# A change to a kernel

A Trainium2 kernel in raw Bass. Each change is traced through the code before it is run; then its result is given, and at the end why.

## The inputs

From the reference program:

~~~python
D_MODEL = 1024
BATCH = 1
SEQ = 1024
DEPTH = 2
CHUNK = 64
Q_BLOCK = 128
HEAD_DIM = 64
ROT_DIM = HEAD_DIM // 4
ROPE_THETA = 500000.0
EPS = 1e-6
N_FOX_HEADS = 8
N_DSA_HEADS = 8
N_IDX_HEADS = 8
IDX_DIM = 64
TOPK_MAX = 256
FOX_W = N_FOX_HEADS * HEAD_DIM
DSA_W = N_DSA_HEADS * HEAD_DIM
EVEN_SIZES = (FOX_W, FOX_W, FOX_W, N_FOX_HEADS,
              DSA_W, HEAD_DIM, HEAD_DIM,
              N_IDX_HEADS * IDX_DIM, IDX_DIM, N_IDX_HEADS)
EVEN_IN = FOX_W * 3 + N_FOX_HEADS + DSA_W + 2 * HEAD_DIM + N_IDX_HEADS * IDX_DIM + IDX_DIM + N_IDX_HEADS
EVEN_MIX = FOX_W + DSA_W
N_SWA_HEADS = 16
N_SWA_KV = 2
WINDOW = 128
WINDOW_CHUNKS = WINDOW // CHUNK
ODD_SIZES = (N_SWA_HEADS * HEAD_DIM, N_SWA_KV * HEAD_DIM, N_SWA_KV * HEAD_DIM)
ODD_IN = N_SWA_HEADS * HEAD_DIM + 2 * N_SWA_KV * HEAD_DIM
ODD_MIX = N_SWA_HEADS * HEAD_DIM
D_FF = 2816
CONV_W = 3
N_EVEN = (DEPTH + 1) // 2
N_ODD = DEPTH // 2
kernel_name = 'hybrid_fox_dsa_swa_convffn'
F32 = jnp.float32
def setup_inputs(seed: int = 0) -> dict:
    key = jax.random.key(seed)
    ks = jax.random.split(key, 16)
    n = jax.random.normal
    x = n(ks[0], (BATCH, SEQ, D_MODEL), F32)
    positions = (jax.random.randint(ks[1], (BATCH, 1), 0, 4096)
                 + jnp.arange(SEQ)[None, :]).astype(jnp.int32)
    norm_gains = 1.0 + 0.05 * n(ks[2], (DEPTH, 4, D_MODEL), F32)
    even_w_in = n(ks[3], (N_EVEN, D_MODEL, EVEN_IN), F32) * D_MODEL ** -0.5
    even_b_forget = 3.0 + 0.5 * n(ks[4], (N_EVEN, N_FOX_HEADS), F32)
    even_w_out = n(ks[5], (N_EVEN, EVEN_MIX, D_MODEL), F32) * EVEN_MIX ** -0.5
    odd_w_qkv = n(ks[6], (N_ODD, D_MODEL, ODD_IN), F32) * D_MODEL ** -0.5
    odd_sinks = 0.5 * n(ks[7], (N_ODD, N_SWA_HEADS), F32)
    odd_w_out = n(ks[8], (N_ODD, ODD_MIX, D_MODEL), F32) * ODD_MIX ** -0.5
    ffn_w_in = n(ks[9], (DEPTH, D_MODEL, 2 * D_FF), F32) * D_MODEL ** -0.5
    ffn_conv_w = n(ks[10], (DEPTH, CONV_W, 2 * D_FF), F32) * CONV_W ** -0.5
    ffn_conv_b = 0.01 * n(ks[11], (DEPTH, 2 * D_FF), F32)
    ffn_w_out = n(ks[12], (DEPTH, D_FF, D_MODEL), F32) * D_FF ** -0.5
    return {'x': x, 'positions': positions, 'norm_gains': norm_gains,
            'even_w_in': even_w_in, 'even_b_forget': even_b_forget, 'even_w_out': even_w_out,
            'odd_w_qkv': odd_w_qkv, 'odd_sinks': odd_sinks, 'odd_w_out': odd_w_out,
            'ffn_w_in': ffn_w_in, 'ffn_conv_w': ffn_conv_w, 'ffn_conv_b': ffn_conv_b,
            'ffn_w_out': ffn_w_out}
def setup_inputs(seed=0):
    import zlib
    import numpy as np
    out = dict(_drawn_inputs(seed))
    spreads = {}
    factors = {'odd_sinks': 8.0, 'ffn_conv_b': 4.343}
    for name, (base, spread) in spreads.items():
        noise = np.random.default_rng([zlib.crc32(name.encode()), seed]).standard_normal(out[name].shape)
        drawn = base * np.exp(spread * noise) if base else spread * noise
        out[name] = __import__('jax').numpy.asarray(drawn.astype(out[name].dtype))
    for name, factor in factors.items():
        out[name] = (out[name] * factor).astype(out[name].dtype)
    return out
~~~

## The kernel

This version passes the check below. Parts that the changes do not touch are left out, as marked.

~~~python
from contextlib import ExitStack
from itertools import accumulate
import numpy as np
import concourse.bass as bass
from concourse import mybir
F32 = mybir.dt.float32
F32R = mybir.dt.float32r
BF16 = mybir.dt.bfloat16
I32 = mybir.dt.int32
U32 = mybir.dt.uint32
ALU = mybir.AluOpType
ACT = mybir.ActivationFunctionType
AX = mybir.AxisListType
P = 128
T = 1024
D = 1024
KT = D // P
TB = T // P
HALF = 512
# ... lines 20 to 34 left out
K_FREQ, K_EPS, K_ONE, K_NROW, K_BIT, K_END = 768, 769, 770, 771, 780, 812
# ... lines 36 to 68 left out
    def sem(self, name):
        Stage.used.append(self.nc.alloc_semaphore(f"{self.name}_{name}"))
        return Stage.used[-1]
# ... lines 72 to 82 left out
def three_passes(pe, outs, w_hi, w_lo, x_hi, x_lo, first, last, onto=False):
# ... lines 84 to 99 left out
def swap_halves(sp, dst, src, landed):
    for base in (0, HD):
        for r in range(2):
            to, of = base + ROT // 2 * r, base + ROT // 2 * (1 - r)
            sp.dma_start(dst[to:to + ROT // 2, :], src[of:of + ROT // 2, :]).then_inc(landed, 16)
# ... lines 105 to 156 left out
def setup_stage(nc, block, g, x, positions, norm_gains, conv_w, conv_b, b_forget, consts, gain, act, fw):
    with Stage(nc, "setup") as st:
# ... lines 159 to 169 left out
        const_in, x_in, small_in, pos_in = st.sem("const_in"), [st.sem(f"x_in{b}") for b in range(TB)], st.sem("small_in"), st.sem("pos_in")
        gain_in = st.sem("gain_in")
# ... lines 172 to 177 left out
        def _(sp):
            xv = x[0].rearrange("(b p) d -> p b d", p=P)
            for b in range(TB):
                sp.dma_start(xin[:, b, :], xv[:, b, :]).then_inc(x_in[b], 16)
# ... lines 182 to 202 left out
        def _(sc):
            sc.dma_start(grow[:], gain.partition_broadcast(P)).then_inc(gain_in, 16)
# ... lines 205 to 211 left out
            def root(b):
                sc.wait_ge(x_in[b], 16)
                if b:
                    sc.wait_ge(sq_done, b)
                sc.activation(junk[:], xin[:, b, :], ACT.Square, accum_out=ss[:, b:b + 1]).then_inc(sq_done, 1)
                sc.wait_ge(sq_done, b + 1)
                sc.activation(std[:, b:b + 1], ss[:, b:b + 1], ACT.Sqrt, bias=g.const[:, K_EPS:K_EPS + 1],
                              scale=1.0 / D).then_inc(std_done, 1)
# ... lines 220 to 260 left out
        def _(dve):
# ... lines 262 to 266 left out
            def angles():
# ... lines 268 to 275 left out
                c2 = float(np.float32(np.round((two_pi - c1) * 2 ** 21) / 2 ** 21))
                c3 = two_pi - c1 - c2
                src = ang
                for c in (c1, c2, c3):
                    link(dve.scalar_tensor_tensor(out=red[:], in0=kturn[:], scalar=float(-c), in1=src[:],
                                                  op0=ALU.mult, op1=ALU.add))
                    src = red
# ... lines 283 to 291 left out
            dve.wait_ge(gain_in, 16)
# ... lines 293 to 321 left out
def even_front_stage(nc, block, g, fw, act, fqk, dq, fv, kk, dv, iw, isc, packs, select, rounds, pre, heads):
    N_KEY, N_MISC, N_IQ, N_FQK, N_DQ, N_FV = fw.N_KEY, fw.N_MISC, fw.N_IQ, fw.N_FQK, fw.N_DQ, fw.N_FV
    ROPED = [N_KEY] + [N_IQ + i for i in range(4)] + [N_DQ + i for i in range(4)]
# ... lines 325 to 344 left out
    with Stage(nc, "front") as st:
# ... lines 346 to 356 left out
        H = [slice(h * HALF, (h + 1) * HALF) for h in range(2)]
# ... lines 358 to 541 left out
        def _(pe):
# ... lines 543 to 607 left out
            values_lo(0, slice(0, 2)).then_inc(fv_done, 1)
            values_lo(1, slice(0, 4)).then_inc(fv_done, 1)
            for b in range(2, TB):
# ... lines 611 to 613 left out
                values_lo(b, slice(0, 4)).then_inc(fv_done, 1)
        @block.vector
        def _(dve):
# ... lines 617 to 619 left out
            def rope_part(n, part):
                r, dst, turned = ROPED.index(n) + 1, dest(n), turned_buffer(n)
                if part == 0:
                    dve.wait_ge(swapped[(r - 1) % 2], 64 * ((r - 1) // 2 + 1))
                    dve.tensor_tensor(dst, dst, g.cos[:], ALU.mult).then_inc(cos_done, 1)
                elif part == 1:
                    dve.tensor_tensor(turned, turned, g.sin[:], ALU.mult).then_inc(sin_done, 1)
                else:
                    dve.wait_ge(cos_done, r)
                    dve.wait_ge(sin_done, r)
                    dve.tensor_tensor(dst, dst, turned, ALU.add).then_inc(rope_done, 1)
# ... lines 631 to 707 left out
KB = 1024
class OddFront:
    N_KEY, N_Q, N_V, N_ALL = 0, 1, 9, 10
    ROPED = list(range(9))
    COLUMN = [C_OK] + [C_OQ + P * i for i in range(8)] + [C_OV]
    PAIRS, ROWS = 4, 8
# ... lines 714 to 723 left out
        self.x_src, self.x_mid, self.gains, self.ps = x_src, x_mid, gains, ps
        self.x_in, self.x_out, self.gain_in = x_in, x_out, gain_in
        self.sq1, self.iv1, self.sq2, self.iv2 = sq1, iv1, sq2, iv2
        self.mixed, self.summed, self.h_ready = mixed, summed, h_ready
        def at(nm, shape, dt, offset):
            return nc.alloc_sbuf_tensor_at(f"odd_{nm}", shape, dt, offset=offset)
# ... lines 730 to 755 left out
        self.g1, self.g2 = at("g1", [P, D], F32, fm_at), at("g2", [P, D], F32, fm_at + 4 * KB)
# ... lines 757 to 767 left out
        self.S, self.TR = ([ps[i][:, HALF * h:HALF * h + HALF] for h in range(2)] for i in (0, 1))
# ... lines 769 to 821 left out
    def sync(self, sp, load_up):
# ... lines 823 to 847 left out
        sp.dma_start(self.g1[:], self.gains[0].partition_broadcast(P)).then_inc(self.gain_in, 16)
        sp.dma_start(self.g2[:], self.gains[1].partition_broadcast(P)).then_inc(self.gain_in, 16)
        rows = self.x_src.rearrange("(b p) d -> b p d", p=P)
        for b in range(TB):
            if b == 0:
                sp.wait_ge(self.rope_done, len(self.ROPED))
            else:
                sp.wait_ge(self.x_out[(b - 1) % 2], 16 * ((b - 1) // 2 + 1))
                sp.wait_ge(self.h_ready, b)
            sp.dma_start(self.x[:], rows[b]).then_inc(self.x_in[b % 2], 16)
# ... lines 858 to 860 left out
    def scalar(self, sc, split_w):
# ... lines 862 to 921 left out
        def first(b):
# ... lines 923 to 926 left out
            if b >= self.BY_POOL:
                sc.wait_ge(self.sq1, b + 1)
                sc.activation(self.var[0][:, b:b + 1], self.ss[0][:, b:b + 1], ACT.Sqrt, bias=self.g.const[:, K_EPS:K_EPS + 1],
                              scale=1.0 / D).then_inc(self.root1, 1)
        def second(b):
            sc.wait_ge(self.summed, b + 1)
            sc.dma_start(self.x_mid.rearrange("(b p) d -> b p d", p=P)[b], self.x[:]).then_inc(self.x_out[b % 2], 16)
            sc.wait_ge(self.sq1, b + 1)
            sc.activation(self.junk[:], self.x[:], ACT.Square, accum_out=self.ss[1][:, b:b + 1]).then_inc(self.sq2, 1)
            if b >= self.BY_POOL:
                sc.wait_ge(self.sq2, b + 1)
                sc.activation(self.var[1][:, b:b + 1], self.ss[1][:, b:b + 1], ACT.Sqrt, bias=self.g.const[:, K_EPS:K_EPS + 1],
                              scale=1.0 / D).then_inc(self.root2, 1)
# ... lines 940 to 1013 left out
    def tensor(self, pe):
        N_KEY, N_V, N_Q, N_ALL, NG = self.N_KEY, self.N_V, self.N_Q, self.N_ALL, self.NG
        act, ident = self.act, self.g.const[:, K_ID:K_ID + P]
        H = [slice(h * HALF, (h + 1) * HALF) for h in range(2)]
# ... lines 1018 to 1127 left out
    def vector(self, dve, up_lo):
        N_KEY, N_V, N_Q, N_ALL, NG, g = self.N_KEY, self.N_V, self.N_Q, self.N_ALL, self.NG, self.g
        def rope(n):
            i = self.ROPED.index(n)
            r, dst, turned = i + 1, self.dest(n)[:], self.swap[i % 2][:]
            dve.wait_ge(self.swapped[i % 2], 64 * (i // 2 + 1))
            dve.tensor_tensor(dst, dst, g.cos[:], ALU.mult).then_inc(self.cos_done, 1)
# ... lines 1135 to 1137 left out
            dve.tensor_tensor(dst, dst, turned, ALU.add).then_inc(self.rope_done, 1)
# ... lines 1139 to 1189 left out
        def first(b):
            if b == 0:
                dve.wait_ge(self.gain_in, 32)
# ... lines 1193 to 1199 left out
            dve.wait_ge(self.x_in[b % 2], 16 * (b // 2 + 1))
# ... lines 1201 to 1429 left out
        def at(nm, shape, dt, offset):
            return nc.alloc_sbuf_tensor_at(f"pre_{nm}", shape, dt, offset=offset)
# ... lines 1432 to 1438 left out
def causal_stage(nc, block, g, ps, heads, dsa_keys, spare, steps, select, rounds, pre):
    parts = [(n, c, min(x["nk"], c + HALF)) for n, x in enumerate(steps) for c in range(0, x["nk"], HALF)]
    N, NPARTS = len(steps), len(parts)
    first = [next(j for j, p in enumerate(parts) if p[0] == n) for n in range(N)]
    last = [j - 1 for j in first[1:]] + [NPARTS - 1]
    RING, TURNS, AHEAD, EXP_AHEAD, NP, ROWS, GRP = 4, 2, 6, 4, 6, 8, 4
# ... lines 1445 to 1451 left out
    with Stage(nc, "mix") as st:
        banks = [x[:, c:c + HALF] for x in ps for c in (0, HALF)]
        TR, O, S = banks[0:TURNS], banks[TURNS:TURNS + 2], banks[TURNS + 2:TURNS + 2 + RING]
# ... lines 1455 to 1483 left out
        def pack_head_hi(act, h, what):
            x, r, k = heads[h]
            own, other = halves(r)
            if what == "own":
                act.wait_ge(S_ready, last[TB * (h - 1) - 1] + 1)
# ... lines 1489 to 1491 left out
            else:
                act.wait_ge(S_ready, last[TB * (h - 1) - 1] + 1)
# ... lines 1494 to 1528 left out
        def _(sp):
            sp.wait_ge(pre.fv_done, TB)
            for h in range(1, NH):
                if h >= 2:
                    sp.wait_ge(S_taken, last[TB * (h - 1) - 1] + 1)
# ... lines 1534 to 1551 left out
        def _(pe):
            def scores(j):
# ... lines 1554 to 1564 left out
                if j >= RING:
                    pe.wait_ge(S_taken, j - RING + 1)
# ... lines 1567 to 1605 left out
        def _(act):
            def exp(n):
                nk = steps[n]["nk"]
                act.wait_ge(S_taken, last[n] + 1)
                act.activation(prob[:, n % NP, 0:nk], prob[:, n % NP, 0:nk], ACT.Exp,
                               bias=low[:, n % ROWS, last[n] - first[n]:last[n] - first[n] + 1], scale=-1.0).then_inc(exp_done, 1)
# ... lines 1612 to 1634 left out
        def _(dve):
            def bias_max(j):
                n, c, e = parts[j]
                i = j - first[n]
                dve.wait_ge(S_ready, j + 1)
                if n >= NP and i == 0:
                    dve.wait_ge(T_ready, last[n - NP] + 1)
# ... lines 1642 to 1647 left out
                dve.tensor_tensor_reduce(prob[:, n % NP, c:e], S[j % RING][:, 0:e - c], bias(n, c, e), -0.125,
                                         low[:, n % ROWS, i - 1:i] if i else BIG, ALU.add, ALU.min,
                                         low[:, n % ROWS, i:i + 1]).then_inc(S_taken, 1)
            def copy(j):
                n, c, e = parts[j]
# ... lines 1653 to 1656 left out
            def normalise(grp):
                x, r = steps[grp * GRP], grp * GRP % ROWS
                dve.wait_ge(summed, last[grp * GRP + GRP - 1] + 1)
# ... lines 1660 to 1667 left out
            for j in range(NPARTS + AHEAD + BEHIND + 1):
# ... lines 1669 to 1675 left out
                while groups < N // GRP and last[groups * GRP + GRP - 1] + AHEAD + BEHIND <= j:
# ... lines 1677 to 1679 left out
def act_halves(nc, name, offset):
    act = Halves(*([nc.alloc_sbuf_tensor_at(f"{name}_{p}{h}", [P, KT, HALF], F32R, offset=offset + 32 * KB * h + 16 * KB * i)
                    for h in range(2)] for i, p in enumerate(("hi", "lo"))))
    act.offset = offset
    return act
def trunk_stage(nc, g, name, layer, act, w_mix, mix_rows, w_in, w_out, gains, x_src, x_mid, x_dst, onward, ps, odd_mixer=None, ahead=None, heads=None):
    PLAIN = 3
    NT_UP = 2 * PLAIN
    NS = FT - PLAIN
    NP = 7 * NS
    A11, S2, S1, S3, A12, S4, A22 = range(7)
    DT = FT // 2
    NQ = 7 * DT
    P1, P7, P6, P4, P5, P2, P3 = range(7)
    WHOLE = 5
# ... lines 1695 to 1699 left out
    def at(nm, shape, dt, offset):
        t = nc.alloc_sbuf_tensor_at(f"{name}_{nm}", shape, dt, offset=offset)
        size = int(np.prod(shape[1:])) * (2 if dt == BF16 else 4)
        ends[0] = max(ends[0], offset + size)
        return t
    if odd_mixer:
        G, SMALL, RING, Y, RAW = base, base + 90 * KB, base + 90 * KB + 512, base + 114 * KB + 512, base + 122 * KB + 512
        odd_input, act = act, act_halves(nc, "odd_act", base + 130 * KB + 512)
    else:
        RING, RAW, Y, G = base, base + 24 * KB, base + 32 * KB, base + 40 * KB
        SMALL = base + 128 * KB
    HALF_OF = act.offset
    whi = [at(f"whi{i}", [P, KT, P], F32R, RING + 8 * KB * i) for i in range(3)]
    wlo = [at(f"wlo{i}", [P, KT, P], F32R, RING + 8 * KB * i + 4 * KB) for i in range(3)]
    y = {x: at(f"y_{x}", [P, T], F32, Y + 4 * KB * i) for i, x in enumerate("gv")}
# ... lines 1715 to 1717 left out
    for i in (1, 2, 3):
        t_hi[i], t_lo[i] = (at(f"t{i}_{part}", [P, QUARTER, HALF], F32R, G + 16 * KB * (i - 1) + 8 * KB * j) for j, part in enumerate(("hi", "lo")))
        t_raw[i] = at(f"t{i}_raw", [P, QUARTER, HALF], F32, G + 16 * KB * (i - 1) + 8 * KB)
    t_hi[4], t_lo[4] = act.hi[1][:, 0:QUARTER, :], act.lo[1][:, 0:QUARTER, :]
    sums_of_x = [at(f"xsum{i}", [P, HALF], F32, G + a * KB) for i, a in enumerate((82, 84, 86, 76))]
    t4_sum = at("t4_sum", [P, QUARTER, HALF], F32, G + 68 * KB)
    raw_pair = [{x: at(f"raw_{x}", [P, KT, P], F32, G + 48 * KB + 4 * KB * i) for i, x in enumerate("gv")}, None]
    w_slots = [G + 56 * KB, G + 60 * KB] + [RING + 8 * KB * (c % 3) + 4 * KB * i for c in range(NT_UP - 3, NT_UP) for i in range(2)]
    NW, NB = len(w_slots), 8
    s_hi = [at(f"s_hi{i}", [P, QUARTER, P], F32R, a) for i, a in enumerate(w_slots)]
    s_lo = [at(f"s_lo{i}", [P, QUARTER, P], F32R, a + 2 * KB) for i, a in enumerate(w_slots)]
    w_sum = [at(f"w_sum{i}", [P, QUARTER, P], F32, G + 64 * KB + 2 * KB * i) for i in range(2)]
    up = {x: at(f"up_{x}", [P, T], F32, G + 68 * KB + 4 * KB * i) for i, x in enumerate("gv")}
    merged = at("merged", [P, HALF], F32, G + 76 * KB)
    gate_out = at("gate_out", [P, T], F32, G + 78 * KB)
    ss1, std1, inv1, ss2, std2, inv2 = (at(n, [P, 2 * TB], F32, SMALL + 64 * i)
                                        for i, n in enumerate(("ss1", "std1", "inv1", "ss2", "std2", "inv2")))
    mhi = at("mhi", [P, KT, D], F32R, G)
    mlo = at("mlo", [P, KT, D], F32R, G + 32 * KB)
    class Norm:
        def __init__(self, nm, rows, ring, th):
            self.g1, self.g2 = at(f"g1{nm}", [P, D], F32, rows), at(f"g2{nm}", [P, D], F32, rows + 4 * KB)
            self.x = [at(f"x{i}{nm}", [P, D], F32, ring + 4 * KB * i) for i in range(2)]
            self.junk = at(f"junk{nm}", [P, D], BF16, ring + 8 * KB)
            self.h = [at(f"h{i}{nm}", [P, D], F32, th + 4 * KB * i) for i in range(2)]
# ... lines 1743 to 1748 stand in the diff
    a_ring = [[at(f"a{part}{i}", [P, HALF], F32R, unit(u) + 2 * KB * j) for j, part in enumerate(("hi", "lo"))] for i, u in enumerate(A_AT)]
    b_ring = [[at(f"b{part}{i}", [P, HALF], F32R, unit(u) + 2 * KB * j) for j, part in enumerate(("hi", "lo"))] for i, u in enumerate(B_AT)]
    b_far = [[at(f"b{part}f{i}", [P, HALF], F32R, G + 66 * KB + 4 * KB * i + 2 * KB * j) for j, part in enumerate(("hi", "lo"))] for i in range(5)]
    b_end = [at(f"b{part}e", [P, HALF], F32R, G + 40 * KB + 2 * KB * j) for j, part in enumerate(("hi", "lo"))]
    b_last = [b_ring[(P3 * DT + j) % 3] for j in range(3)] + [a_ring[(P2 * DT + 8 + j) % 3] for j in range(2)] + b_far + [b_end]
    NR = 4
    raw_ring = [at(f"draw{i}", [P, HALF], F32, RAW + 2 * KB * i) for i in range(NR)]
    a11, a21, a22, a12 = quarters = [at(f"a{x}", [P, DT, HALF], F32, G + 22 * KB * i) for i, x in enumerate(("11", "21", "22", "12"))]
    s4_lo, s4_hi = (at(f"s4_{x}", [P, DT, HALF], F32R, G + a * KB) for a, x in ((0, "lo"), (44, "hi")))
    wt = at("wt", [P, DT, HALF], F32, R)
    c2 = at("c2", [P, TB // 2, D], F32, R + 32 * KB)
    c11 = at("c11", [P, TB // 2, HALF], F32, Y)
# ... lines 1761 to 1767 left out
    H = [slice(h * HALF, (h + 1) * HALF) for h in range(2)]
# ... lines 1769 to 1773 left out
    rows_of = lambda t: t.rearrange("(b p) d -> b p d", p=P)
    ident = g.const[:, K_ID:K_ID + P]
    with Stage(nc, name) as st:
        st.sb("arena", [P, (194 * KB + 512 if odd_mixer else 129 * KB) // 4])
        raw_in = [st.sem(f"raw_in{i}") for i in range(2 if odd_mixer else 4)]
        gain_in = [st.sem(f"gain_in{i}") for i in range(2)]
        x_in, x_out = [st.sem(f"x_in{i}") for i in range(2)], [st.sem(f"x_out{i}") for i in range(2)]
# ... lines 1781 to 1796 left out
        s_hi_done, s_lo_done, product_done = st.sem("s_hi_done"), st.sem("s_lo_done"), st.sem("product_done")
        first_done, merge_done, part_done, third_done, c11_done, c12_done, c21_done, c22_done = (
            st.sem(x) for x in ("first_done", "merge_done", "part_done", "third_done", "c11_done", "c12_done", "c21_done", "c22_done"))
        gated_out, gated_in, far_in = st.sem("gated_out"), [st.sem(f"gated_in{i}") for i in range(4)], [st.sem(f"far_in{i}") for i in range(4)]
        row_in, wt_in = [st.sem(f"row_in{i}") for i in range(NR)], [st.sem(f"wt_in{i}") for i in range(4)]
        a_hi, a_lo, b_hi, b_lo, s4_hi_done, s4_lo_done = (st.sem(x) for x in ("a_hi", "a_lo", "b_hi", "b_lo", "s4_hi", "s4_lo"))
        sum_done = st.sem("sum_done")
# ... lines 1804 to 1810 stand in the diff
                                     sq1, iv1, sq2, iv2, mixed, summed, h_ready)
        FIRST_STEPS = in_order("heads0 heads1 mix0 mix1 heads2 heads3 mix2 heads4 heads5 mix3 heads6 heads7 mix4 mix5 mix6 mix7")
        heads_bank = lambda b: ps[2 + b % 2].rearrange("p (k c) -> p k c", k=KT)
        last_in = lambda n, ring: n + (NP - 1 - n) // ring * ring
        slot_free = lambda u: last_in(2 + u, NW) + 1
        MIXES = 0 if odd else TB
        if ahead:
            next_in, next_hi, next_lo = [st.sem(f"next_in{i}") for i in range(2)], st.sem("next_hi"), st.sem("next_lo")
            next_raw = [at(f"next_raw{i}", [P, KT, P], F32, unit(2 + i)) for i in range(2)]
            next_w = [[at(f"next_{part}{i}", [P, KT, P], F32R, unit(u + j)) for i, u in enumerate((0, 4))] for j, part in enumerate(("hi", "lo"))]
# ... lines 1821 to 1823 left out
        def ps_bank(i):
            return ps[i // 2][:, H[i % 2]]
        def out_bank(p, b):
            return ps_bank(out_bank_index(p, b))
# ... lines 1828 to 1833 left out
        def a_slot(q):
            p, j = divmod(q, DT)
            return (s4_hi[:, j, :], s4_lo[:, j, :]) if p == P3 else [t[:] for t in a_ring[q % 3]]
        def b_slot(q):
            p, j = divmod(q, DT)
            return [t[:] for t in (b_last[j] if p == P3 else b_ring[q % 3])]
# ... lines 1840 to 1853 left out
        def wait_slot(eng, q, part):
            if q < 3:
                eng.wait_ge(product_done, slot_free((A_AT if part == "a" else B_AT)[q]))
            else:
                eng.wait_ge(step_done, q - 2)
        def steps_of(n):
            return n * DT
        sum_at = {}
        for q in range(-1, steps_of(P3)):
# ... lines 1863 to 1869 left out
        def out_bank_index(p, b):
            return (X_AT if p in (P1, P6, P5, P3) else Y_AT)[b]
        def out_h_of(b):
            return c2[:, b, :] if b < TB // 2 else n_out.h[b % 4][:]
# ... lines 1874 to 1888 left out
        with nc.Block() as block:
            @block.sync
            def _(sp):
                def load_gains(i, norm, first, second):
                    sp.dma_start(norm.g1[:], first.partition_broadcast(P)).then_inc(gain_in[i], 16)
                    if second is not None:
                        sp.dma_start(norm.g2[:], second.partition_broadcast(P)).then_inc(gain_in[i], 16)
                def load_x(n):
                    if n >= 2:
                        sp.wait_ge(x_out[n % 2], 16 * (n // 2))
                    if 2 <= n < TB + 2:
                        sp.wait_ge(h_ready, n - 1 if not odd or n < TB else TB)
                    elif n >= TB + 2 and onward:
                        sp.wait_ge(out_h, n - TB - 1)
                    src = rows_of(x_src if n < TB else x_mid)[n % TB]
                    sp.dma_start((n_mid if n < TB else n_out).x[n % 2][:], src).then_inc(x_in[n % 2], 16)
# ... lines 1905 to 1913 left out
                def load_pair(r):
# ... lines 1915 to 1918 left out
                    for j, x in enumerate("gv"):
# ... lines 1920 to 1926 left out
                def load_row(q):
# ... lines 1928 to 1930 left out
                    else:
                        sp.wait_ge(b_lo, q - NR + 1)
                    r = j if p in (P1, P7, P6) else DT + j
                    c = H[0] if p in (P2, P1, P6, P4) else H[1]
                    sp.dma_start(raw_ring[q % NR][:], wo[r * P:(r + 1) * P, c]).then_inc(row_in[q % NR], 16)
                def load_wt(j):
# ... lines 1937 to 1940 left out
                    sp.dma_start(wt[:, j, :], wo[(DT + j) * P:(DT + j + 1) * P, H[1]]).then_inc(wt_in[j % 4], 16)
                def load_quarter(i):
# ... lines 1943 to 1956 left out
                    sp.dma_start(quarters[x][:, j, :], gated_dram[f, :, H[h]]).then_inc(sems[u % 4], 16)
                def mix_loads():
                    for k in range(KT):
                        if k >= 4:
                            sp.wait_ge(mlo_done, k - 3)
                        for i, r in enumerate(mix_rows(k)):
# ... lines 1963 to 2000 left out
                for q in range(NR, NQ):
# ... lines 2002 to 2013 left out
                        load_quarter(3 * DT + q - 24)
                    for n, at_step in ((2, steps_of(P2) + 10), (3, steps_of(P3) + 3)):
                        if q == at_step:
                            load_x(TB + n)
                    if q == steps_of(P2) + 2:
                        sp.wait_ge(a_lo, steps_of(P5) + DT)
# ... lines 2020 to 2026 stand in the diff
                        sp.dma_start(next_raw[i][:], w.rearrange("(k p) c -> p k c", p=P)[:, :, columns[i]:columns[i] + P]).then_inc(next_in[i], 16)
                    load_x(n)
            @block.scalar
            def _(sc):
                def first(n, src):
                    sc.wait_ge(mix_ready, n + 1)
                    sc.activation(n_mid.junk[:], src[:], ACT.Square, accum_out=ss1[:, n:n + 1]).then_inc(sq1, 1)
                    sc.wait_ge(sq1, n + 1)
                    sc.activation(std1[:, n:n + 1], ss1[:, n:n + 1], ACT.Sqrt, bias=g.const[:, K_EPS:K_EPS + 1],
                                  scale=1.0 / D).then_inc(rt1, 1)
                def store_x(n):
                    sc.wait_ge(summed, n + 1)
                    sc.dma_start(rows_of(x_mid)[n], n_mid.x[n % 2][:]).then_inc(x_out[n % 2], 16)
                def second(n):
# ... lines 2041 to 2043 left out
                    sc.activation(std2[:, n:n + 1], ss2[:, n:n + 1], ACT.Sqrt, bias=g.const[:, K_EPS:K_EPS + 1],
                                  scale=1.0 / D).then_inc(rt2, 1)
                def split_h(n, src):
                    sc.wait_ge(turned, n + 1)
                    sc.activation(act.block(act.hi, n), src[:].rearrange("p (k c) -> p k c", k=KT), ACT.Copy).then_inc(hi_done, 1)
# ... lines 2049 to 2053 left out
                def step_hi(q):
                    p, j = divmod(q, DT)
                    if p < P3:
# ... lines 2057 to 2070 left out
                    if p in (P2, P1, P3):
# ... lines 2072 to 2080 left out
                    if p < P3 or j < 5:
                        wait_slot(sc, q, "b")
                    elif j < 10:
                        sc.wait_ge(a_lo, min(steps_of(P2) + 2 * (j - 5) + 2, steps_of(P3)))
                    sc.activation(b_slot(q)[0], b_source(q), ACT.Copy).then_inc(b_hi, 1)
                    if p in (P5, P2) and (q - steps_of(P5)) % 2 == 0:
                        n = (q - steps_of(P5)) // 2
                        sc.wait_ge(sum_done, sum_at["s4", n])
                        sc.wait_ge(a_lo, steps_of(P4) + DT)
                        sc.activation(s4_hi[:, n, :], a11[:, n, :], ACT.Copy).then_inc(s4_hi_done, 1)
                def keep(p, b):
                    sc.wait_ge(step_done, steps_of(p + 1))
                    dst, kept = {P1: (c11[:, b, :], p1_kept), P7: (c2[:, b, H[1]], p7_kept), P6: (c2[:, b, H[0]], u2_kept)}[p]
                    sc.activation(dst, out_bank(p, b), ACT.Copy).then_inc(kept, 1)
                def part_square(b):
                    sc.wait_ge(o11_done, b + 1)
                    sc.activation(n_out.junk[:, H[0]], c11[:, b, :], ACT.Square, accum_out=ss1[:, b:b + 1]).then_inc(part_sq, 1)
                    sc.wait_ge(part_sq, b + 1)
                def out_first(b):
                    n = TB + b
                    if b == 0:
                        sc.wait_ge(a_lo, steps_of(P5) + DT)
                    if b < TB // 2:
                        sc.wait_ge(o21_done, b + 1)
                        sc.wait_ge(o22_done, b + 1)
                        src, shift = c2[:, b, :], g.const[:, K_EPS:K_EPS + 1]
                    else:
                        sc.wait_ge(o12_done, b - TB // 2 + 1)
                        sc.wait_ge(part_ready, 1)
                        src, shift = out_bank(P3, b - TB // 2), std1[:, b - TB // 2:b - TB // 2 + 1]
                    sc.activation(n_out.junk[:] if b < TB // 2 else n_out.junk[:, H[0]], src, ACT.Square, accum_out=ss1[:, n:n + 1]).then_inc(out_sq1, 1)
                    sc.wait_ge(out_sq1, b + 1)
# ... lines 2113 to 2118 stand in the diff
                        return
                    sc.activation(n_out.junk[:], n_out.x[n % 2][:], ACT.Square, accum_out=ss2[:, n:n + 1]).then_inc(out_sq2, 1)
                    sc.wait_ge(out_sq2, b + 1)
                    sc.activation(std2[:, n:n + 1], ss2[:, n:n + 1], ACT.Sqrt, bias=g.const[:, K_EPS:K_EPS + 1],
                                  scale=1.0 / D).then_inc(out_rt2, 1)
                def out_split(b):
                    if not onward:
# ... lines 2126 to 2152 left out
                def tap_last(x, i):
                    if i < PLAIN:
                        u = 2 * i + "gv".index(x)
                        sc.wait_ge(tile_done, u + 1)
                        src = ps[u % 4]
                    else:
                        for part in (c11_done, c12_done) if x == "g" else (c21_done, c22_done):
                            sc.wait_ge(part, i - PLAIN + 1)
                        src = up[x]
                    if i:
                        sc.wait_ge(gate_done, i)
                    sc.activation(y[x][:], src[:], ACT.Identity, bias=biasw(x, i), scale=tapw(x, 2, i)).then_inc(tap2[x], 1)
# ... lines 2165 to 2167 left out
                def token_sums_hi(k):
                    for j, i in enumerate((1, 3, 2)):
# ... lines 2170 to 2183 left out
                def first_product(r):
# ... lines 2185 to 2187 left out
                    sc.activation(up["g"][:, H[0]], bank(7 * r + A11), ACT.Copy).then_inc(first_done, 1)
# ... lines 2189 to 2237 left out
                for q in range(5, steps_of(P2)):
                    step_hi(q)
                    for p in (P1, P7, P6):
                        if 0 <= q - steps_of(p + 1) - 2 < TB // 2:
                            keep(p, q - steps_of(p + 1) - 2)
                for what, b in LAST_STEPS:
                    if what == "step":
                        step_hi(steps_of(P2) + b)
# ... lines 2246 to 2249 left out
                    elif what == "second":
                        out_second(b)
                    elif what == "split":
                        out_split(b)
                    elif what == "next" and ahead:
                        sc.wait_ge(next_in[b], 16)
# ... lines 2256 to 2262 stand in the diff
                    pool.wait_ge(whi_done, u + 1)
                    pool.tensor_tensor(wlo[u % 3][:], raw_up[u % 2][:], whi[u % 3][:].bitcast(F32), ALU.subtract).then_inc(up_lo, 1)
                def s_lo_part(m):
                    r, q = divmod(m, 7)
                    pool.wait_ge(s_hi_done, m + 1)
                    pool.tensor_tensor(s_lo[m % NW][:], weight_of(r, q), s_hi[m % NW][:].bitcast(F32), ALU.subtract).then_inc(s_lo_done, 1)
# ... lines 2269 to 2275 left out
                for i in range(2):
                    pool.wait_ge(x_out[i], 16 * TB // 2)
# ... lines 2278 to 2288 left out
                for q in range(BY_POOL):
# ... lines 2290 to 2292 left out
                    pool.tensor_tensor(b_slot(q)[1], b_source(q), b_slot(q)[0].bitcast(F32), ALU.subtract).then_inc(b_lo, 1)
# ... lines 2294 to 2299 left out
            def _(pe):
                def turn(n, dst):
                    pe.wait_ge(h_ready, n + 1)
                    for k in range(KT):
                        mm = pe.transpose(dst[:, k * P:(k + 1) * P], n_mid.h[n % 2][:, k * P:(k + 1) * P], ident)
                    mm.then_inc(turned, 1)
                def up_half(u, h, between=None):
                    for k in range(KT):
                        if between is not None and k == KT // 2:
                            between()
                        mm = three_passes(pe, [ps[u % 4][:, H[h]]], whi[u % 3][:, k, :], wlo[u % 3][:, k, :],
                                          [act.hi[h][:, k, :]], [act.lo[h][:, k, :]], k == 0, k == KT - 1)
                    return mm
                def up_tile(u):
# ... lines 2314 to 2320 left out
                    for k in range(KT):
                        mm = three_passes(pe, [ps[u % 4][:, h] for h in H], whi[u % 3][:, k, :], wlo[u % 3][:, k, :],
# ... lines 2323 to 2356 left out
                def block_step(q, b):
                    p, j = divmod(q, DT)
                    (hi, lo), (w_hi, w_lo) = a_slot(q), b_slot(q)
                    tok = slice(b * P, (b + 1) * P)
                    if j == 0:
                        wait_out_bank(p, b)
                    return three_passes(pe, [out_bank(p, b)], hi[:, tok], lo[:, tok], [w_hi], [w_lo], j == 0 and p in (P2, P1, P7), j == DT - 1, onto=p in (P6, P4, P5, P3))
                def wait_step(q):
                    p, j = divmod(q, DT)
                    if p < P3:
# ... lines 2367 to 2369 left out
                    pe.wait_ge(b_lo, q + 1)
                def out_turn(b):
                    if not onward:
                        return
                    pe.wait_ge(out_h, b + 1)
                    for i in range(2 * b, 2 * b + 2):
# ... lines 2376 to 2378 left out
                        for k in range(4):
                            c = (4 * (i % 2) + k) * P
                            mm = pe.transpose(turn_bank(i)[:, k * P:(k + 1) * P], out_h_of(b)[:, c:c + P], ident)
# ... lines 2382 to 2453 left out
                for q in range(steps_of(P3) + WHOLE):
# ... lines 2455 to 2457 left out
                    mm.then_inc(step_done, 1)
                for b in range(TB // 2):
# ... lines 2460 to 2464 left out
                    mm.then_inc(o12_done, 1)
                out_turn(TB // 2)
                for i in range(2 if ahead else 0):
# ... lines 2468 to 2470 left out
                    else:
                        pe.wait_ge(out_mixed, TB // 2 + 1)
# ... lines 2473 to 2481 left out
            def _(dve):
                def mix(n, src):
                    if n == 0:
                        dve.wait_ge(gain_in[0], 32)
                    dve.wait_ge(rt1, n + 1)
                    dve.reciprocal(inv1[:, n:n + 1], std1[:, n:n + 1]).then_inc(iv1, 1)
# ... lines 2488 to 2492 left out
                def add(n):
                    dve.wait_ge(mixed, n + 1)
                    dve.wait_ge(x_in[n % 2], 16 * (n // 2 + 1))
# ... lines 2496 to 2508 left out
                def taps(x, i):
                    src = ps[(2 * i + "gv".index(x)) % 4] if i < PLAIN else up[x]
# ... lines 2511 to 2522 left out
                def x_sums(k):
                    for j, (h, row) in enumerate(((0, k), (1, k), (1, QUARTER + k), (0, QUARTER + k))):
# ... lines 2525 to 2528 left out
                def token_sums(k):
# ... lines 2530 to 2542 left out
                    for j, i in enumerate((1, 3, 2)):
# ... lines 2544 to 2556 left out
                def merge(r):
                    dve.wait_ge(first_done, r + 1)
                    dve.wait_ge(product_done, 7 * r + S2 + 1)
                    dve.tensor_tensor(merged[:], up["g"][:, H[0]], bank(7 * r + S2), ALU.add).then_inc(merge_done, 1)
                    dve.wait_ge(merge_done, r + 1)
                    dve.wait_ge(product_done, 7 * r + S1 + 1)
                    dve.tensor_tensor(up["g"][:, H[1]], merged[:], bank(7 * r + S1), ALU.add).then_inc(part_done, 1)
                def last_corner(r):
                    dve.wait_ge(part_done, r + 1)
                    dve.wait_ge(product_done, 7 * r + S3 + 1)
                    dve.tensor_tensor(up["v"][:, H[1]], up["g"][:, H[1]], bank(7 * r + S3), ALU.add).then_inc(c22_done, 1)
                    dve.tensor_tensor(up["v"][:, H[0]], merged[:], bank(7 * r + S3), ALU.add).then_inc(third_done, 1)
                def first_corner(r):
                    dve.wait_ge(product_done, 7 * r + A12 + 1)
                    dve.tensor_tensor(up["g"][:, H[0]], up["g"][:, H[0]], bank(7 * r + A12), ALU.add).then_inc(c11_done, 1)
                def upper_corner(r):
                    dve.wait_ge(product_done, 7 * r + S4 + 1)
                    dve.wait_ge(c22_done, r + 1)
                    dve.tensor_tensor(up["g"][:, H[1]], up["g"][:, H[1]], bank(7 * r + S4), ALU.add).then_inc(c12_done, 1)
                def lower_corner(r):
                    dve.wait_ge(product_done, 7 * r + A22 + 1)
                    dve.wait_ge(third_done, r + 1)
                    dve.tensor_tensor(up["v"][:, H[0]], up["v"][:, H[0]], bank(7 * r + A22), ALU.add).then_inc(c21_done, 1)
                def step_sums(q):
                    if q >= NQ:
# ... lines 2582 to 2597 left out
                def later_sums(q):
# ... lines 2599 to 2610 left out
                    elif p in (P5, P2) and (q - steps_of(P5)) % 2 == 0:
                        n = (q - steps_of(P5)) // 2
                        dve.wait_ge(s4_hi_done, n + 1)
                        dve.tensor_tensor(s4_lo[:, n, :], a11[:, n, :], s4_hi[:, n, :].bitcast(F32), ALU.subtract).then_inc(s4_lo_done, 1)
                def step_lo(q):
                    p, j = divmod(q, DT)
                    step_sums(q + 1)
                    if p < P3:
# ... lines 2619 to 2623 left out
                    dve.tensor_tensor(lo, b_source(q), hi.bitcast(F32), ALU.subtract).then_inc(b_lo, 1)
                    for n in range(LATE_FROM[q], LATE_FROM[q + 1]) if q < DT else (q,):
                        later_sums(n)
                def out11(b):
                    dve.wait_ge(p1_kept, b + 1)
                    dve.wait_ge(step_done, steps_of(P2 + 1))
                    dve.tensor_tensor(c11[:, b, :], c11[:, b, :], out_bank(P2, b), ALU.add).then_inc(o11_done, 1)
                def out21(b):
                    dve.wait_ge(u2_kept, b + 1)
                    dve.wait_ge(step_done, steps_of(P4 + 1))
                    dve.tensor_tensor(c2[:, b, H[0]], c2[:, b, H[0]], out_bank(P4, b), ALU.add).then_inc(o21_done, 1)
                def out22(b):
                    dve.wait_ge(p7_kept, b + 1)
                    dve.wait_ge(step_done, steps_of(P5 + 1))
                    dve.tensor_tensor(c2[:, b, H[1]], c2[:, b, H[1]], out_bank(P5, b), ALU.add).then_inc(o22_done, 1)
# ... lines 2639 to 2667 stand in the diff
                        return
                    dve.wait_ge(out_rt2, b + 1)
                    dve.reciprocal(inv2[:, n:n + 1], std2[:, n:n + 1]).then_inc(out_iv2, 1)
                    dve.wait_ge(out_iv2, b + 1)
                    dve.scalar_tensor_tensor(out=out_h_of(b), in0=n_out.x[n % 2][:], scalar=inv2[:, n:n + 1], in1=n_out.g2[:],
                                             op0=ALU.mult, op1=ALU.mult).then_inc(out_h, 1)
                def out_split(b):
                    if not onward:
# ... lines 2676 to 2708 left out
                for i in range(2):
                    dve.wait_ge(x_out[i], 16 * TB // 2)
# ... lines 2711 to 2742 left out
                dve.wait_ge(b_lo, BY_POOL)
# ... lines 2744 to 2747 left out
                for q in range(5, steps_of(P2)):
                    step_lo(q)
                    if 0 <= q - steps_of(P4 + 1) - 2 < TB // 2:
                        out21(q - steps_of(P4 + 1) - 2)
                for what, b in LAST_STEPS:
                    if what == "step":
                        step_lo(steps_of(P2) + b)
# ... lines 2755 to 2760 left out
                    elif what == "mix":
                        out_mix(b)
                    elif what == "add":
                        out_add(b)
# ... lines 2765 to 2769 left out
def build(nc, x, positions, norm_gains, even_w_in, even_b_forget, even_w_out, odd_w_qkv, odd_sinks, odd_w_out,
# ... lines 2771 to 2775 left out
    with Stage(nc, "main") as st:
# ... lines 2777 to 2784 left out
        x_mid = nc.dram_tensor("x_mid", [T, D], F32).ap()
# ... lines 2786 to 2854 left out
~~~

## The check

Each version is built for the chip and then run in the instruction-level simulator with its race detector on. The run must end, and the outputs must be finite and agree with the reference within bounds. A version can fail by a data race, a semaphore race, a deadlock, NaN or inf, wrong values, a read of memory that it has not written, or a refusal by the build. The simulator fills memory that was never written with NaN and refuses most reads of bytes that still belong to an earlier tile. The race detector takes semaphore waits and drains, with what follows from them, as order. Queue order serves between TensorE's matmuls and transposes, except in the row-tile case below; on another engine it does not order a compute instruction's write after an earlier compute instruction's read, whatever the distance. It also counts as data races, when nothing orders them, two engines on one PSUM bank and 32-partition quadrant, reads included; two matmuls from different row tiles of one tiling mode into one bank and quadrant; and two Pool instructions in which different Q7 cores both read or both write the same 16 partitions, the cores being counted from each operand's start partition. A wait on an engine's compute instruction covers its earlier compute instructions. Most reads of SBUF or PSUM bytes last written under another tensor's name are refused, padding included.

## Change 1, to the kernel above

~~~diff
--- before.py
+++ after.py
@@ -1743,6 +1743,7 @@
     R = HALF_OF
     n_mid = Norm("m", G + 64 * KB, G + 72 * KB, Y)
     n_out = Norm("o", G + 22 * KB, G + 30 * KB, RAW)
+    last_x = None if onward else at("x_last", [P, D], F32, RING + 4 * KB)
     n_out.h += [at(f"h{i}o", [P, D], F32, G + 4 * KB * (i - 2)) for i in (2, 3)]
     unit = lambda u: RING + 4 * KB * u
     A_AT, B_AT = (3, 5, 1), (4, 0, 2)
@@ -1804,7 +1805,9 @@
         step_done, p1_kept, p7_kept, u2_kept = (st.sem(x) for x in ("step_done", "p1_kept", "p7_kept", "u2_kept"))
         o11_done, o21_done, o22_done, o12_done = (st.sem(x) for x in ("o11_done", "o21_done", "o22_done", "o12_done"))
         part_sq, part_ready = st.sem("part_sq"), st.sem("part_ready")
+        tail_in, tail_out = (None, None) if onward else (st.sem("tail_in"), st.sem("tail_out"))
         out_sq1, out_rt1, out_iv1, out_mixed, out_summed = (st.sem(f"out_{x}") for x in ("sq1", "rt1", "iv1", "mixed", "summed"))
+        out_gained = st.sem("out_gained")
         out_sq2, out_rt2, out_iv2, out_h, out_turned, out_hi, out_lo = (st.sem(f"out_{x}") for x in ("sq2", "rt2", "iv2", "h", "turned", "hi", "lo"))
         odd = odd_mixer and OddFront(nc, g, st, base, odd_input, act, *odd_mixer, w_mix, mix_rows, x_src, x_mid, gains, ps,
                                      ([ss1, ss2], [std1, std2], [inv1, inv2]), x_in, x_out, gain_in[0],
@@ -2020,7 +2023,10 @@
                         load_gains(1, n_out, gains[2], gains[3])
                         load_x(TB)
                         load_x(TB + 1)
-                for n in range(TB + 4, 2 * TB):
+                if not onward:
+                    sp.wait_ge(step_done, steps_of(P3))
+                    sp.dma_start(last_x[:], rows_of(x_mid)[TB - 1]).then_inc(tail_in, 16)
+                for n in range(TB + 4, 2 * TB if onward else 2 * TB - 1):
                     for i in range(2 if ahead and n == TB + 4 else 0):
                         w, columns = ahead
                         sp.wait_ge(step_done, steps_of(P3) + WHOLE)
@@ -2113,6 +2119,11 @@
                     sc.activation(std1[:, n:n + 1], ss1[:, n:n + 1], ACT.Sqrt, bias=shift, scale=1.0 / D).then_inc(out_rt1, 1)
                 def out_second(b):
                     n = TB + b
+                    if b == TB - 1 and not onward:
+                        for i, h in enumerate(H):
+                            sc.wait_ge(out_summed, TB + i)
+                            sc.dma_start(rows_of(x_dst)[b][:, h], last_x[:, h]).then_inc(tail_out, 16)
+                        return
                     sc.wait_ge(out_summed, b + 1)
                     sc.dma_start(rows_of(x_dst)[b], n_out.x[n % 2][:]).then_inc(x_out[n % 2], 16)
                     if not onward:
@@ -2256,7 +2267,9 @@
                         sc.wait_ge(step_done, steps_of(P3) + WHOLE)
                         sc.activation(next_w[0][b][:], next_raw[b][:], ACT.Copy).then_inc(next_hi, 1)
                 for i in range(2):
-                    sc.wait_ge(x_out[i], 16 * TB)
+                    sc.wait_ge(x_out[i], 16 * (TB if onward or i == 0 else TB - 1))
+                if not onward:
+                    sc.wait_ge(tail_out, 32)
             @block.gpsimd
             def _(pool):
                 def lo(u):
@@ -2639,29 +2652,46 @@
                 def part_bias():
                     dve.wait_ge(part_sq, TB // 2)
                     dve.tensor_scalar(std1[:, 0:TB // 2], ss1[:, 0:TB // 2], 1.0 / D, EPS, ALU.mult, ALU.add).then_inc(part_ready, 1)
-                def out_mix(b):
+                def root(b):
                     n = TB + b
-                    if b == 0:
-                        dve.wait_ge(gain_in[1], 32 if onward else 16)
                     dve.wait_ge(out_rt1, b + 1)
                     dve.reciprocal(inv1[:, n:n + 1], std1[:, n:n + 1]).then_inc(out_iv1, 1)
                     dve.wait_ge(out_iv1, b + 1)
+                def out_mix(b):
+                    n, later = TB + b, b - TB // 2
+                    if b == 0:
+                        dve.wait_ge(gain_in[1], 32 if onward else 16)
+                    if later < 0:
+                        root(b)
+                        dve.scalar_tensor_tensor(out=out_h_of(b), in0=c2[:, b, :], scalar=inv1[:, n:n + 1], in1=n_out.g1[:],
+                                                 op0=ALU.mult, op1=ALU.mult).then_inc(out_mixed, 1)
+                        return
+                    if later >= 2:
+                        dve.wait_ge(step_done, steps_of(P3) + WHOLE)
+                    else:
+                        dve.wait_ge(b_lo, NQ)
+                    dve.tensor_tensor(out_h_of(b)[:, H[0]], c11[:, later, :], n_out.g1[:, H[0]], ALU.mult).then_inc(out_gained, 1)
+                    dve.wait_ge(o12_done, later + 1)
+                    dve.tensor_tensor(out_h_of(b)[:, H[1]], out_bank(P3, later), n_out.g1[:, H[1]], ALU.mult).then_inc(out_mixed, 1)
+                def out_add(b):
+                    n, whole = TB + b, slice(0, D)
                     if b < TB // 2:
-                        parts = [(out_h_of(b), c2[:, b, :], slice(0, D))]
+                        dve.wait_ge(out_mixed, b + 1)
+                        dve.wait_ge(x_in[n % 2], 16 * (n // 2 + 1))
+                        dve.tensor_tensor(n_out.x[n % 2][:], n_out.x[n % 2][:], out_h_of(b), ALU.add).then_inc(out_summed, 1)
+                        return
+                    root(b)
+                    dve.wait_ge(out_gained, b - TB // 2 + 1)
+                    dve.wait_ge(out_mixed, b + 1)
+                    last = b == TB - 1 and not onward
+                    if last:
+                        dve.wait_ge(tail_in, 16)
                     else:
-                        if b >= TB // 2 + 2:
-                            dve.wait_ge(step_done, steps_of(P3) + WHOLE)
-                        else:
-                            dve.wait_ge(b_lo, NQ)
-                        parts = [(out_h_of(b)[:, H[0]], c11[:, b - TB // 2, :], H[0]), (out_h_of(b)[:, H[1]], out_bank(P3, b - TB // 2), H[1])]
-                    for dst, src, c in parts:
-                        mixed_now = dve.scalar_tensor_tensor(out=dst, in0=src, scalar=inv1[:, n:n + 1], in1=n_out.g1[:, c], op0=ALU.mult, op1=ALU.mult)
-                    mixed_now.then_inc(out_mixed, 1)
-                def out_add(b):
-                    n = TB + b
-                    dve.wait_ge(out_mixed, b + 1)
-                    dve.wait_ge(x_in[n % 2], 16 * (n // 2 + 1))
-                    dve.tensor_tensor(n_out.x[n % 2][:], n_out.x[n % 2][:], out_h_of(b), ALU.add).then_inc(out_summed, 1)
+                        dve.wait_ge(x_in[n % 2], 16 * (n // 2 + 1))
+                    x = last_x if last else n_out.x[n % 2]
+                    for c in H if last else (whole,):
+                        dve.scalar_tensor_tensor(out=x[:, c], in0=out_h_of(b)[:, c], scalar=inv1[:, n:n + 1], in1=x[:, c],
+                                                 op0=ALU.mult, op1=ALU.add).then_inc(out_summed, 1)
                 def out_scale(b):
                     n = TB + b
                     if not onward:
~~~

### Trace

**1. The hunks.**
- H1: adds SBUF tensor `last_x` [128, 1024] fp32 at `RING + 4 * KB`, only when not `onward`.
- H2: adds semaphores `tail_in`, `tail_out` (not `onward`) and `out_gained`.
- H3: SP waits `step_done >= steps_of(P3)`, loads `x_mid` row block 7 into `last_x`; the loop drops n = 15.
- H4: `out_second(7)` stores `last_x` in halves, waiting `out_summed` at TB + i, incrementing `tail_out`.
- H5: final ScalarE waits: `x_out[1]` lowered to 16·7, `tail_out` 32.
- H6: `root(b)` split off. For b >= 4, `out_mix` multiplies by `g1` only and no longer waits `out_rt1`; `out_add` calls `root` and applies `inv1`.

**2. Numbers.** TB = 8. FT is left out; D_FF = 2816 = 22·128 and the `22 * KB` quarters give DT = 11, NQ = 77. Order `P1, P7, P6, P4, P5, P2, P3 = range(7)`, so `steps_of(P2)` = 55, `steps_of(P3)` = 66, and + WHOLE = 71. `step_done` rises once per q in `range(steps_of(P3) + WHOLE)` and ends at 71.

**3. Who else owns the bytes of `last_x`?** `unit(u) = RING + 4 KB·u`, so `last_x` is unit(1). `A_AT = (3, 5, 1)` puts `a_ring[2]` there; `B_AT = (4, 0, 2)` does not use it. `a_slot(q)` uses `a_ring[q % 3]` for p < P3; the last is q = 65, 65 % 3 = 2. Does P3 reuse it through `b_last`? Entries 3 and 4 are `a_ring[(55 + 8 + j) % 3]`: 63 % 3 = 0 and 64 % 3 = 1, units 3 and 5. Entries 0 to 2 are units 4, 0, 2. Unit 1 is unused in P3. `step_done >= 66` means step 65's matmuls have completed, and those followed its hi/lo writers through `wait_step`. The wait closes the overlap.

**4. First read of `last_x`.** The DMA writes all 4 KiB per partition under that name, and `out_add(7)` has `dve.wait_ge(tail_in, 16)`. The source, `x_mid` block 7, was stored in the middle phase; DVE and Pool wait `x_out[i] >= 16 * TB // 2` before the down steps, and step 66 depends on their `b_lo`. The DRAM read is ordered.

**5. DMA counts.** `x_out[0]`: n = 0, 2, 4, 6 and 8, 10, 12, 14 give 8·16 = 128, as waited. `x_out[1]`: n = 1, 3, 5, 7 and 9, 11, 13 give 7·16 = 112 = 16·(TB − 1). `load_x(14)` waits `x_out[0] >= 112`, met after n = 12's store. `tail_out` gets two increments and is waited only at the full 32. All agree.

**6. `out_summed` in the last layer.** b = 0 to 6 give 7. b = 7 gives 8 after half 0 and 9 after half 1. ScalarE waits TB + 0 = 8 and TB + 1 = 9. Each store reads only the half just finished. The two DVE halves touch disjoint columns of `last_x` and `out_h_of(7)`.

**7. Arithmetic.** Old: h = src·inv·g1, x + h. New: h = src·g1, then `h * inv1 + x`. Only rounding differs. Operands: `tensor_tensor` has one PSUM input; `scalar_tensor_tensor` has SBUF inputs all starting at partition 0. Both are legal.

**8. Writes of `out_h_of(b)` for b >= 4.** These are `n_out.h[b % 4]`: h0, h1 at RAW, h2, h3 at G and G + 4 KB. The waits `b_lo >= NQ` (b = 4, 5; raw ring drained, DVE's own reads included) and `step_done >= 71` (b = 6, 7) are kept. h2 and h3 overlay `s4_lo[:, 0:4]`, read by P3 steps j < 5, which step 71 covers. The half-0 write reads `c11[:, later]`, written by DVE's `out11`. The old order came through `out_rt1` and `part_ready`. It now needs `b_lo >= 77`, which covers `out11` only if that ran earlier on DVE; LAST_STEPS is left out. For b = 6, 7 earlier waits in `out_add(4)` carry it if that precedes. This point stays open.

**9. What order did `out_rt1` give on PSUM?** `out_first(b)` for b >= 4 on ScalarE:
`sc.wait_ge(o12_done, b - TB // 2 + 1)`, then `sc.activation(... src ...)` with `src = out_bank(P3, b - 4)`, incrementing `out_sq1`, then Sqrt incrementing `out_rt1`. The old `out_mix(b)` began with `dve.wait_ge(out_rt1, b + 1)`, so DVE's read of `out_bank(P3, b - 4)` followed ScalarE's read. The new code:
`dve.wait_ge(o12_done, later + 1)`, then `dve.tensor_tensor(..., out_bank(P3, later), ...)`.

**10. Trip b = 4.** ScalarE waits `o12_done >= 1` and `part_ready >= 1`, then reads X_AT[0], all 128 partitions. DVE waits `b_lo >= 77` and `o12_done >= 1`, then reads the same bank. Does any wait place ScalarE's Square before DVE's read? DVE's last wait on ScalarE's roots is `root(3)`, `out_rt1 >= 4`, which covers b = 3 only. `b_lo >= 77` implies `b_hi` of step 76, but PE's final loop needs all steps before `o12_done` reaches 1, so that copy precedes `out_first(4)` on ScalarE. `root(4)` now sits in `out_add(4)`, which waits `out_mixed >= 5` and must come after `out_mix(4)`. Does any wait place DVE's read first? `out_first(4)` waits on `o12_done` and `part_ready`, neither of which depends on `out_mixed >= 5`. An indirect order would need `out_second`-type waits on `out_summed >= 5`, which needs `root(4)` and therefore `out_first(4)` itself. Neither order exists.

**11. Later trips.** For b = 7 DVE may have done `root(6)`, which covers ScalarE through b = 6 only; bank X_AT[3] is again read by both after `o12_done >= 4`. The path at b = 4 does not depend on `onward`, so layer 0 meets it too. The Trainium skill, PSUM — Partial Sum Buffer, states that a ScalarE read and a VectorE read on one bank and quadrant collide, and the check counts reads against reads as a race.

**12. Remaining places.** PE's `pe.wait_ge(out_mixed, TB // 2 + 1)` formerly implied ScalarE had left bank X_AT[0]; now it covers only DVE's read, a second possible conflict with a PE write, whose target lines are left out. Deadlock: `out_mix` waits on less, and `out_add` waits `out_rt1`, which the old earlier `out_mix` already required. No new cycle appears.

**13. Weighing.** Counts, aliasing of `last_x` and arithmetic close. The unordered ScalarE and VectorE reads of `out_bank(P3, 0)` at b = 4 follow from printed lines on every schedule and come first, in layer 0. Steps 8 and 12 are possible faults of the same class. The forecast is a data race, a PSUM bank conflict.

Verdict before the run: it fails with a data race (chance of passing: 6 in 100).

### Result

The version failed with a data race.

~~~text
PsumBankConflict: PSUM bank conflict (core 0): Activation READ(trunk_ps1) and the earlier DVE READ(trunk_ps1) both use PSUM bank 2, partitions 0-31, and nothing orders them: the earlier instruction is DVE instruction #1600 and engine Activation is only synchronized with DVE instructions through #1596.
Prior Instruction I-15718 : DVE TensorTensor wait:S[l0_o12_done]>=1 out=[dt.float32@l0_h0o_7811_set+512:[[1024, 128], [1, 512]]] in=[dt.float32@trunk_ps1_set:[[1024, 128], [1, 512]], dt.float32@l0_g1o_7806_set+512:[[1024, 128], [1, 512]]] op=AluOpType.mult  update:S[l0_out_mixed]++1
Current Instruction I-9754 : ACT Activation wait:S[l0_part_ready]>=1 out=[dt.bfloat16@l0_junko_7810_set:[[1024, 128], [1, 512]], dt.float32@l0_ss1_7791_set+12:[[16, 128], [1, 1]]] in=[dt.float32@trunk_ps1_set:[[1024, 128], [1, 512]], 0, 1, 0] func=ActivationFunctionType.Square  update:S[l0_out_sq1]++1
~~~

## Trying a fix

Steps 9 and 10 found it: `l0_o12_done` at 1 releases DVE's `l0_out_mixed` multiply, and `l0_ss1` column 12 marks Activation's `out_first(4)`; both read `trunk_ps1`, bank 2. DVE must wait for `out_sq1`, the Square alone, so the multiply still need not await the Sqrt.

~~~diff
--- before.py
+++ after.py
@@ -2673,4 +2673,5 @@
                     dve.tensor_tensor(out_h_of(b)[:, H[0]], c11[:, later, :], n_out.g1[:, H[0]], ALU.mult).then_inc(out_gained, 1)
                     dve.wait_ge(o12_done, later + 1)
+                    dve.wait_ge(out_sq1, b + 1)
                     dve.tensor_tensor(out_h_of(b)[:, H[1]], out_bank(P3, later), n_out.g1[:, H[1]], ALU.mult).then_inc(out_mixed, 1)
                 def out_add(b):
~~~

`out_first` increments `out_sq1` once per b, so `b + 1` orders each Square before DVE's read, and PE's wait on `out_mixed` again covers both readers. The former `out_rt1` wait was stronger, so no deadlock is expected. That wait also forced `part_bias` ahead of `out_mix(4)`; its `part_sq` wait covers `out11`, closing step 8. The remaining risk is a hidden fault around `last_x` in the last layer, judged small. Chance of passing: 88 in 100.

The patched version passed the check.

The run confirms that waiting for `out_sq1` removes the reported conflict with no second fault; it was not made on a chip. The patch cures the fault and keeps the multiply free of the Sqrt, giving up only its start before the Square ends. The kept `o12_done` wait is implied by the new one. "DVE must wait" is too strong: an order with ScalarE second would also separate the reads. No test isolates `last_x`.

## Why change 1 failed

The deciding rule is in the check and in the Trainium skill, PSUM — Partial Sum Buffer: two engines on one bank and 32-partition quadrant collide, reads included. Before the change, the `out_rt1` wait at the head of `out_mix(b)` protected these lines, because the Sqrt follows the Square. A chip would likely be harmed (not run): that page reports error status 1004 and wrong read data when such reads overlap.

The trace in hindsight. Steps 9 and 10 decided it: they named the lost `out_rt1` wait and the two reads at b = 4. Step 3's list of owners was short: `wlo[0]`, `s_hi[3]` and `s_lo[3]` also lie in unit 1, and with `ahead` so does the low part of the first `next_w` slot, so "Unit 1 is unused in P3" holds only where `ahead` is not set; the patched version keeps `last_x` there and passes. Step 8 gave the readers of `s4_lo[:, 0:4]` as P3 steps j < 5; they are j < 4, and the wait for 71 covers them all the same. Its doubt about `c11[:, later, :]` closes by argument: the old `out_mix(4)` needed `part_ready`, so `part_bias`, with its `part_sq` wait, stands earlier on VectorE, and that wait covers `out11`. Step 12's doubt is removed by the patch, since `out_mixed >= 5` again implies `out_sq1 >= 5`. Step 2 inferred FT from D_FF; steps 3 and 4 relied on partly unprinted `wait_step` and on where the `x_out` waits stand; steps 10 and 11, and with them step 13's "on every schedule", assumed an order in the unprinted LAST_STEPS.

To carry over. When a wait on another engine's semaphore is removed or moved later, list the PSUM reads and writes it used to precede and check whether another engine reads or writes the same bank and 32-partition quadrant with no other order between them. A shared wait on the matmul's semaphore orders each reader after TensorE but not the two readers against each other.
